# A change to a kernel

A Trainium2 kernel in raw Bass. Each change is traced through the code before it is run; then its result is given, and at the end why.

## The inputs

From the reference program:

~~~python
D_MODEL = 2048
BATCH = 1
SEQ = 128
DEPTH = 2
DEC_BATCH = 1
DEC_SEQ = 128
PAST_LEN = 128
GRID_W = 64
N_MIXERS = 2
N_HEADS = 16
HEAD_DIM = D_MODEL // N_HEADS
NA_ROWS_MAX = 8
NA_COLS = 16
RPB_R = 2 * NA_ROWS_MAX - 1
RPB_C = 2 * NA_COLS - 1
S5_CH = 16
S5_GROUPS = D_MODEL // S5_CH
S5_P = 64
Q_BLOCK = 128
EPS = 1e-6
DT_MIN = 0.001
DT_MAX = 0.1
kernel_name = "hybrid_na_s5_prefix_denoise_step"
_drawn_inputs = setup_inputs
def setup_inputs(seed: int = 0) -> dict:
    key = jax.random.key(seed)
    ks = jax.random.split(key, 32)
    f32 = jnp.float32
    d = D_MODEL
    sd = d ** -0.5
    def nrm(k, shape, s=1.0):
        return jax.random.normal(k, shape, f32) * s
    n_idx = jnp.arange(S5_P, dtype=f32)
    return {
        "x_prompt": nrm(ks[0], (BATCH, SEQ, d)),
        "x_sample": nrm(ks[1], (DEC_BATCH, DEC_SEQ, d)),
        "cache_l0_k": nrm(ks[2], (DEC_BATCH, PAST_LEN, N_HEADS, HEAD_DIM)),
        "cache_l0_v": nrm(ks[3], (DEC_BATCH, PAST_LEN, N_HEADS, HEAD_DIM)),
        "state_l1_s5": nrm(ks[4], (DEC_BATCH, 2, 2, S5_GROUPS, S5_P), 0.5),
        "c": nrm(ks[5], (DEC_BATCH, d)),
        "c_ctx": nrm(ks[6], (d,)),
        "l0_norm_g": 1.0 + nrm(ks[7], (d,), 0.1),
        "l0_w_ada": nrm(ks[8], (d, 3 * d), 0.5 * sd),
        "l0_b_ada": nrm(ks[9], (3 * d,), 0.01),
        "l0_w_in": nrm(ks[10], (d, 4 * d), sd),
        "l0_rpb": nrm(ks[11], (N_HEADS, RPB_R, RPB_C), 0.1),
        "l0_w_out": nrm(ks[12], (d, d), sd),
        "l1_norm_g": 1.0 + nrm(ks[13], (d,), 0.1),
        "l1_w_ada": nrm(ks[14], (d, 3 * d), 0.5 * sd),
        "l1_b_ada": nrm(ks[15], (3 * d,), 0.01),
        "l1_w_in": nrm(ks[16], (d, 2 * d), sd),
        "l1_a_re": -0.5 + nrm(ks[17], (2, S5_GROUPS, S5_P), 0.01),
        "l1_a_im": jnp.pi * n_idx + nrm(ks[18], (2, S5_GROUPS, S5_P), 0.01),
        "l1_log_dt": jax.random.uniform(ks[19], (2, S5_GROUPS), f32,
                                        minval=math.log(DT_MIN), maxval=math.log(DT_MAX)),
        "l1_b_re": nrm(ks[20], (2, S5_GROUPS, S5_P, S5_CH), (2.0 * S5_CH) ** -0.5),
        "l1_b_im": nrm(ks[21], (2, S5_GROUPS, S5_P, S5_CH), (2.0 * S5_CH) ** -0.5),
        "l1_c_re": nrm(ks[22], (2, S5_GROUPS, S5_CH, S5_P), (2.0 * S5_P) ** -0.5),
        "l1_c_im": nrm(ks[23], (2, S5_GROUPS, S5_CH, S5_P), (2.0 * S5_P) ** -0.5),
        "l1_d": nrm(ks[24], (d,)),
        "l1_w_glu": nrm(ks[25], (d, d), sd),
        "l1_b_glu": nrm(ks[26], (d,), 0.01),
        "l1_w_out": nrm(ks[27], (d, d), sd),
        "final_norm_g": 1.0 + nrm(ks[28], (d,), 0.1),
    }
def setup_inputs(seed=0):
    import zlib
    import numpy as np
    out = dict(_drawn_inputs(seed))
    spreads = {}
    factors = {'cache_l0_k': 2.937,
     'l0_b_ada': 4.257,
     'l0_rpb': 64.0,
     'l1_b_ada': 3.047,
     'l1_a_re': 20.615,
     'l1_b_glu': 64.0,
     'l1_c_re': 3.219,
     'l1_c_im': 3.234}
    for name, (base, spread) in spreads.items():
        noise = np.random.default_rng([zlib.crc32(name.encode()), seed]).standard_normal(out[name].shape)
        drawn = base * np.exp(spread * noise) if base else spread * noise
        out[name] = __import__('jax').numpy.asarray(drawn.astype(out[name].dtype))
    for name, factor in factors.items():
        out[name] = (out[name] * factor).astype(out[name].dtype)
    return out
~~~

## The kernel

This version passes the check below. Parts that the changes do not touch are left out, as marked.

~~~python
import math
from contextlib import ExitStack
import concourse.bass as bass
from concourse import mybir
import numpy as np
F32 = mybir.dt.float32
F32R = mybir.dt.float32r
ALU = mybir.AluOpType
ACT = mybir.ActivationFunctionType
AX = mybir.AxisListType.X
P = 128
D = 2048
KT = D // P
NS = 2
BN = 512
CK = 4
NCK = KT // CK
# ... lines 18 to 22 left out
NEG = -1e30
S5G, S5P, S5C = 128, 64, 16
CH = 4
NCH = P // CH
# ... lines 27 to 33 left out
B_IN0, B_OUT0, B_IN1, B_GLU, B_OUT1, B_END = 0, 16, 20, 28, 32, 36
A_EARLY = 8
UB = 2 * NCK
NU = B_END * UB
AHEAD = 3
# ... lines 39 to 46 stand in the diff
ROUND = 1.5 * 2.0 ** 23
# ... lines 48 to 55 stand in the diff
B_PAIR = B_GLU
ORDER_AT = tuple(UB * (B_IN1 + 1 + w) + 4 for w in range(NW))
# ... lines 58 to 81 left out
Y_AT = tuple(x + (4 if w < 2 else 3) for w, x in enumerate(HY_AT))
X_AT = {226: 3, 230: 4, 231: 5, 234: 6, 235: 7}
# ... lines 84 to 93 stand in the diff
    return next(((w, k - x) for w, x in enumerate(starts) if 0 <= k - x < n), None)
def quarters_at(starts, k):
# ... lines 96 to 104 stand in the diff
    return a % 12 >= 8
def fins(b):
    return sum(1 + is_gate(ada_beside(x)) for x in range(b) if ada_beside(x) is not None)
def fin_bank(b):
    return 4 if b == B_IN1 else 7
def ada_order(b):
    return sum(ada_beside(x) is not None for x in range(b))
def build(nc, d):
    with ExitStack() as ctx:
# ... lines 114 to 118 left out
        raw = at("raw", [P, 4, CK * BN], 0)
        whi = at("whi", [P, 4, 2, BN], 32 * K, F32R)
        wlo = at("wlo", [P, 4, 2, 2, BN], 0, F32R)
        araw = at("araw", [P, 2, CK * BN], 64 * K)
        xhi = at("xhi", [P, KT, NS, P], 80 * K, F32R)
        xlo = at("xlo", [P, KT, NS, P], 96 * K, F32R)
        X = at("X", [P, NS, D], 112 * K)
        gate = at("gate", [P, NS, D], 128 * K)
        WA = at("WA", [P, NS, D], 144 * K)
# ... lines 128 to 140 left out
        adasb = at("adasb", [P, 2, BN], m + 10 * K)
# ... lines 142 to 148 left out
        bias_b = at("bias_b", [P, BN], ar + 14 * K)
        kc_b = at("kc_b", [P, BN], ar + 16 * K)
        vc_b = at("vc_b", [P, BN], ar + 18 * K)
# ... lines 152 to 185 left out
        ps = ctx.enter_context(nc.psum_tensor("ps", [P, 8, BN], F32))
        band_d = nc.dram_tensor("band_scratch", (NW, 4, 4, 2, S5C, NDL * S5C), F32).ap()
        bt_d = nc.dram_tensor("btab_scratch", (NW, P, NR * 2 * P), F32).ap()
        ct_d = nc.dram_tensor("ctab_scratch", (NW, P, 4, 2 * CH * GQ * S5C), F32).ap()
        u_d = nc.dram_tensor("u_scratch", (NS * P, D), F32).ap()
# ... lines 191 to 193 left out
        s_const, s_pole, s_x = sem("const_in"), sem("poles_in"), sem("x_in")
        s_parb, s_parc = sem("b_params_in"), sem("c_params_in")
        s_raw = [sem(f"raw_in{i}") for i in range(4)]
        s_araw = [sem(f"araw_in{i}") for i in range(2)]
        s_hi, s_lo, s_wused = sem("w_hi"), sem("w_lo"), sem("w_used")
        s_ada0, s_ada1 = sem("ada_early_used"), sem("ada_used")
        s_cz, s_cond, s_adasb = sem("cond_zero"), sem("cond_ready"), sem("ada_sb")
        s_adaE, s_adaEout = sem("ada_early_fin"), sem("ada_early_out")
        s_adafin, s_adaout, s_bg = sem("ada_fin"), sem("ada_out"), sem("bgate_in")
        s_evA, s_evV = sem("acc_evacuated_act"), sem("acc_evacuated_dve")
        s_tp, s_taff, s_xhi, s_xlo = sem("t_pe"), sem("t_affine"), sem("x_hi"), sem("x_lo")
# ... lines 205 to 207 left out
        s_btm, s_btT, s_bs = sem("b_table"), sem("b_tr"), sem("b_staged")
# ... lines 209 to 211 left out
        s_band, s_bandsb, s_bandd, s_bandout = sem("band_pe"), sem("band_sb"), sem("band_d"), sem("band_stored")
        s_attin, s_kvout = sem("att_in"), sem("kv_out")
        s_qT, s_qTsb, s_kT, s_kTsb = sem("qT_pe"), sem("qT_sb"), sem("kT_pe"), sem("kT_sb")
        s_sc, s_sub, s_prob = sem("scores"), sem("scores_shifted"), sem("probs")
        s_pT, s_pTsb, s_pv, s_og = sem("pT_pe"), sem("pT_sb"), sem("pv"), sem("gated_o")
        s_x2in, s_stat, s_rstd, s_xn = sem("x_again"), sem("square_sums"), sem("rstd"), sem("x_normed")
# ... lines 218 to 234 left out
        def wait_evacuated(eng, b):
            if b < B_OUT0:
                eng.wait_ge(s_evA, NS * (b + 1))
            elif b < B_IN1:
                eng.wait_ge(s_evV, NS * (b - B_OUT0 + 1))
            elif b < B_GLU:
# ... lines 241 to 246 stand in the diff
                n[0] += 1
# ... lines 248 to 251 left out
        def _(sp):
# ... lines 253 to 262 stand in the diff
                        sp.wait_ge(s_bsout[half], 16 * NQ)
                    sp.wait_ge(s_ctout, 16 * NQ)
                    sp.wait_ge(s_bandout, 128 * NW)
                if n >= 4:
# ... lines 267 to 287 stand in the diff
                            sp.wait_ge(s_ada1, n - 1)
                        sp.dma_start(araw[:, n % 2], d["wada"][ada_beside(b), :, c]).then_inc(s_araw[n % 2], 16)
            for c in range(NCK):
                sp.wait_ge(s_fin, c + 1)
                cols = slice(c * BN, (c + 1) * BN)
                sp.dma_start(d["y"][:, :, cols].rearrange("s p c -> p s c"), X[:, :, cols]).then_inc(s_out, 16)
            sp.wait_ge(s_out, 64)
        @block.gpsimd
        def _(pool):
# ... lines 297 to 345 left out
            def store_bands(w):
                pool.wait_ge(s_bandd, 4 * (w + 1))
                for j in range(4):
                    for e in range(2):
                        p0 = 32 * j + 16 * e
                        pool.dma_start(band_d[w, :, j, e].rearrange("q c k -> c q k"),
# ... lines 352 to 384 stand in the diff
                pool.dma_start(X[:, st], d["x"][st]).then_inc(s_x2in, 16)
            quarter(12)
            for i in range(1, 4):
                quarter(12 + i)
                pool.wait_ge(s_adaout, 16 + 2 * i)
                gate_bias(4 + i)
            store_bands(NW - 1)
            for half in range(2):
                pool.wait_ge(s_bsout[half], 16 * NQ)
# ... lines 394 to 476 left out
        def _(pe):
            mm = nc.tensor.matmul
            tr = nc.tensor.transpose
            def ada_chunk(bank, rhs, c):
                for j in range(CK):
                    last = mm(ps[32 * j:32 * j + 32, bank], cT32[:, c * CK + j], rhs[:, j * BN:(j + 1) * BN],
                              start=c == 0, stop=c == NCK - 1)
                return last
            def ada_columns(a, out):
                for i in range(4):
                    last = mm(out[:, 2 * i:2 * i + 2], adasb[:, a % 2, i * P:(i + 1) * P], sel2[:],
                              start=True, stop=True)
# ... lines 489 to 501 stand in the diff
                    for half in range(2):
# ... lines 503 to 512 stand in the diff
                                if n >= 1:
                                    pe.wait_ge(s_bandd, n)
                            for r in range(2):
                                for ri in range(2):
                                    c0 = (2 * r + ri) * P
                                    src = bt[:, ri, 4 * half + 2 * r:4 * half + 2 * r + 2].rearrange("p e c -> p (e c)")
                                    last = tr(ps[:, 5 + half, c0:c0 + P], src, ident[:])
                            last.then_inc(s_btT, 1)
                    if k == units[3]:
# ... lines 522 to 527 stand in the diff
                            for ri in range(2):
                                for j in range(4):
                                    lhs = (bbf, bbb)[half][:, ri, 2 * j:2 * j + 2].rearrange("p e c -> p (e c)")
                                    j0 = (0, 2)[half]
                                    rhs = ce[:, ri, j0:j0 + CH].rearrange("p s (j e) c -> p e s j c", e=2)[:, :, :, j]
                                    out = ps[32 * j:32 * j + 32, 5, half * P:(half + 1) * P]
# ... lines 534 to 545 stand in the diff
                if i in (0, 2):
                    pe.wait_ge(s_xn, 4 * (i // 2) + g // 2 + 1)
                if i == 3:
# ... lines 549 to 559 stand in the diff
                if b in STAGES:
                    pe.wait_ge(s_xlo, TG * STAGES.index(b) + u + 1)
# ... lines 562 to 574 stand in the diff
                for st in range(NS):
                    for h in range(HB):
                        last = tr(ps[:, dst_bank + st, h * P:(h + 1) * P], src[:, st, h * P:(h + 1) * P], ident[:])
# ... lines 578 to 595 stand in the diff
                    pe.wait_ge(s_bs, 2 * (3 * hb + 3))
                    pe.wait_ge(s_attin, 48 * (hb + 1))
                    pe.wait_ge(s_adaout, fins(b))
# ... lines 599 to 622 left out
            def modulation(b, u):
                a0 = ada_beside(b - 1)
                a1 = ada_beside(b)
                if a0 is not None and u == 2:
                    pe.wait_ge(s_adasb, A_EARLY + ada_order(b))
                    if fins(b - 1) > 0:
                        pe.wait_ge(s_adaout, fins(b - 1))
                    if b % 4 == 3 and b < B_OUT0:
                        pe.wait_ge(s_sub, 3 * (b // 4 + 1))
                    elif 4 <= b < B_OUT0:
                        pe.wait_ge(s_pTsb, 3 * (b // 4))
                    if is_gate(a0):
                        last = mm(ps[:, fin_bank(b)], selbc[:, 0], adasb[:, a0 % 2], start=True, stop=True)
                    else:
                        last = ada_columns(a0, ps[:, fin_bank(b)])
                    last.then_inc(s_adafin, 1)
                if a0 is not None and u == 4 and is_gate(a0):
                    pe.wait_ge(s_adaout, fins(b - 1) + 1)
                    mm(ps[:, fin_bank(b)], selbc[:, 1], adasb[:, a0 % 2], start=True, stop=True).then_inc(s_adafin, 1)
                if a1 is not None and u % 4 == 3:
                    for c in (u // 2 - 1, u // 2):
# ... lines 644 to 650 stand in the diff
                if w == 0:
                    pe.wait_ge(s_adaout, fins(B_END))
# ... lines 653 to 699 left out
            def s5_beside(k):
# ... lines 701 to 706 left out
                if k == Y_AT[NW - 1] + 4:
                    pe.wait_ge(s_scan, NW)
                    pe.wait_ge(s_ysb, 4 * NW)
# ... lines 710 to 715 stand in the diff
                    pe.wait_ge(s_og, 8)
                if u == 0 and b == B_IN1:
                    pe.wait_ge(s_bandd, NQ)
                    pe.wait_ge(s_bs, 2 * NQ)
                if u == 0 and b == B_GLU:
# ... lines 721 to 727 stand in the diff
                    transposed(stage(k), g)
                unit(k, b, u)
# ... lines 730 to 735 stand in the diff
        def _(act):
            af = nc.scalar.activation
            act.wait_ge(s_const, 16 * 6)
            act.wait_ge(s_cz, 1)
            af(cT32[:, :, 0:NS], condT[:], ACT.Silu).then_inc(s_cond, 1)
            def square_sums(src, c, junk, before):
                for st in range(NS):
                    if before + st > 0:
                        act.wait_ge(s_stat, before + st)
                    af(junk(st), src[:, st, c * BN:(c + 1) * BN], ACT.Square,
                       accum_out=stat[:, 24 + NS * c + st:25 + NS * c + st]).then_inc(s_stat, 1)
            def junk_bank(st):
# ... lines 748 to 750 left out
            def scale_rows(i, src, dst):
                act.wait_ge(s_rstd, 2 * i + 1)
                af(stat[:, 8 * i + 4:8 * i + 6], stat[:, 8 * i + 2:8 * i + 4], ACT.Sqrt).then_inc(s_stat, 1)
                act.wait_ge(s_rstd, 2 * i + 2)
                for c in range(NCK):
                    cols = slice(c * BN, (c + 1) * BN)
                    for st in range(NS):
                        last = af(dst[:, st, cols], src[:, st, cols], ACT.Copy, scale=stat[:, 8 * i + 6 + st:8 * i + 7 + st])
                    last.then_inc(s_xn, 1)
            act.wait_ge(s_pole, 16 * 3)
            af(tmp[:, 3], tmp[:, 0], ACT.Exp).then_inc(s_exp, 1)
            act.wait_ge(s_ang, 1)
# ... lines 763 to 771 stand in the diff
                    for half in range(2):
                        if k == units[1] + half:
                            if n >= 1:
                                act.wait_ge(s_bsout[half], 16 * n)
                            act.wait_ge(s_btT, 2 * n + half + 1)
                            af(bs[:, half].rearrange("p x c -> p (x c)"), ps[:, 5 + half], ACT.Copy).then_inc(s_bs, 1)
                            c0 = (n % 4 * 2 + half) * BN
                            act.wait_ge(s_bs, 2 * n + half + 1)
                            act.dma_start(bt_d[n // 4, :, c0:c0 + BN], bs[:, half].rearrange("p x c -> p (x c)")).then_inc(s_bsout[half], 16)
                    if k == units[3]:
# ... lines 782 to 784 left out
                        bank = ps[:, 5]
# ... lines 786 to 806 stand in the diff
                act.wait_ge(s_tp, n + 1)
                done = TG // 2 * (i // 2) + g // 2 + 1
# ... lines 809 to 827 stand in the diff
                    if j == 0:
                        act.wait_ge(s_qT, hb)
                    elif j == 1:
# ... lines 831 to 836 left out
                        act.wait_ge(s_og, 2 * hb)
# ... lines 838 to 851 stand in the diff
                if (j, u) == (3, 1):
                    for i in range(3):
                        act.wait_ge(s_sub, 3 * hb + i + 1)
                        af(pr[:, i], pr[:, i], ACT.Exp).then_inc(s_prob, 1)
# ... lines 856 to 861 left out
            def s5_ordered(w):
# ... lines 863 to 865 left out
                for e in range(2):
                    dst = u2p[:].rearrange("p v (e t c) -> p v e t c", e=2, t=CH)[:, :, e]
                    af(dst, u2[:, :, e].rearrange("p t (v c) -> p v t c", c=S5C), ACT.Copy).then_inc(s_u2p, 1)
            def s5_transposed(w, i):
                act.wait_ge(s_uT, 2 * w + i + 1)
                dst = utf[:, w].rearrange("p (g v) m -> p v g m", g=2)[:, 4 * i:4 * i + 4]
# ... lines 872 to 902 left out
            def s5_outputs(w, q):
# ... lines 904 to 908 left out
                dst = ys[:, :, 64 * q:64 * q + 64].rearrange("p t (r c) -> p t r c", r=4)
# ... lines 910 to 917 left out
            def s5_beside(k):
# ... lines 919 to 929 left out
                if k == Y_AT[NW - 1] + 4:
# ... lines 931 to 959 stand in the diff
                        if w >= 2:
                            act.wait_ge(s_ubout[w % 2], 32 * (w // 2))
                        for st in range(NS):
                            af(ub[w % 2][:, st], ps[:, 2 * (b % 2) + st], ACT.Copy).then_inc(s_evA, 1)
# ... lines 964 to 974 left out
                    if b == B_IN1 - 1:
                        act.wait_ge(s_stat, 17)
                        scale_rows(1, X, WA)
                    if B_GLU <= b < B_OUT1:
                        for st in range(NS):
                            n = NS * (b - B_GLU) + st
                            act.wait_ge(s_evV, NS * (B_IN1 - B_OUT0) + n + 1)
# ... lines 982 to 988 stand in the diff
            scale_rows(2, X, WA)
        @block.vector
        def _(dve):
# ... lines 992 to 1106 left out
            def shift_or_scale(src, lay, a0, kt0, nk, done):
                nb = (nk + 3) // 4
                for isc in range(2):
                    a = a0 + 4 * isc
                    if src[isc] is None:
                        continue
                    val = src[isc]
                    bias = bT[:, a:a + nb].rearrange("p a i -> p (a i)").unsqueeze(2).to_broadcast([P, nk, NS])
                    if isc == 0:
                        last = tt(shT[:, lay, kt0:kt0 + nk], val, bias, ALU.add)
                    else:
                        t = modt[:, 0:nk * NS].rearrange("p (k s) -> p k s", s=NS)
                        seq(tt(t, val, bias, ALU.add))
# ... lines 1120 to 1134 stand in the diff
                lay = i // 2
                dve.wait_ge(s_tp, n + 1)
# ... lines 1137 to 1149 stand in the diff
            def over_keys(x):
                return x.unsqueeze(2).to_broadcast([P, HB, P])
# ... lines 1152 to 1180 left out
            def modulation(b, u):
                a0 = ada_beside(b - 1)
                if a0 is None or not (u == 3 or u == 5 and is_gate(a0)):
                    return
                part = (u - 3) // 2
                dve.wait_ge(s_adafin, fins(b - 1) + part + 1)
                i = a0 % 4
                if is_gate(a0):
                    dve.wait_ge(s_bg, 16 * (4 * (a0 // 12) + i + 1))
                    if a0 >= 12:
                        wait_evacuated(dve, b - 1)
                    tt(gate[:, part, i * BN:(i + 1) * BN], ps[:, fin_bank(b)], bgate[:], ALU.add).then_inc(s_adaout, 1)
                else:
                    val = ps[:, fin_bank(b), 0:4 * NS].rearrange("p (k s) -> p k s", s=NS)
                    scale = a0 % 12 >= 4
                    shift_or_scale((None, val) if scale else (val, None), a0 // 12, a0 - 4 * scale, 4 * i, 4, s_adaout)
# ... lines 1197 to 1229 left out
            def s5_beside(k):
                for due in SCAN.get(k, ()):
                    scan(*due)
# ... lines 1233 to 1249 stand in the diff
                    if w == 0:
                        wait_evacuated(dve, B_GLU - 1)
                    dve.wait_ge(s_yin[w], 16)
# ... lines 1253 to 1261 stand in the diff
                            dve.wait_ge(s_x2in, 32)
                        residual(b, 0, pr)
                    if b == B_IN1 - 1:
                        mean_squares(1)
                    if B_GLU <= b < B_OUT1:
                        c0 = (b - B_GLU) * BN
                        dve.wait_ge(s_wused, k + 1)
# ... lines 1269 to 1277 left out
                        for st in range(NS):
                            n = NS * (b - B_GLU) + st
                            dve.wait_ge(s_gsig, n + 1)
                            g_ = WA[:, st, c0:c0 + BN]
                            tt(g_, g_, tg[:, 2 + st], ALU.mult).then_inc(s_g, 1)
                    if b == B_OUT1:
# ... lines 1284 to 1290 stand in the diff
                                modulated(i, g)
                        for g in range(AHEAD):
                            low(i, g)
            mean_squares(2)
            for c in range(NCK):
                cols = slice(c * BN, (c + 1) * BN)
# ... lines 1297 to 1342 left out
    bias = np.where(ok[None], i["l0_rpb"][:, dr, dc], f(NEG))
# ... lines 1344 to 1350 left out
    st = i["state_l1_s5"][0].reshape(2, 2, NW, 2, NR, S5P)
# ... lines 1352 to 1369 left out
~~~

## The check

Each version is built for the chip and then run in the instruction-level simulator with its race detector on. The run must end, and the outputs must be finite and agree with the reference within bounds. A version can fail by a data race, a semaphore race, a deadlock, NaN or inf, wrong values, a read of memory that it has not written, or a refusal by the build. The simulator fills memory that was never written with NaN and refuses most reads of bytes that still belong to an earlier tile.

## Change 1, to the kernel above

~~~diff
--- before.py
+++ after.py
@@ -39,8 +39,10 @@
 TG = KT // 2
 STAGES = (B_IN0, B_OUT0, B_IN1, B_GLU, B_OUT1)
 def table_units(n):
+    if n < 3:
+        return ((4, 6, 8, 10, 11), (12, 14, 14, 19, 20), (17, 21, 21, 27, 28))[n]
     if n < 12:
-        steps = ((1, 3, 4, 7, 8), (11, 14, 15, 17, 18), (18, 21, 22, 27, 28))[n % 3] if n else (4, 6, 7, 9, 10)
+        steps = ((1, 3, 4, 7, 8), (11, 14, 15, 17, 18), (18, 21, 22, 27, 28))[n % 3]
         return tuple(UB * 4 * (n // 3) + u for u in steps)
     steps = ((2, 5, 6, 8, 9), (9, 11, 12, 14, 15), (16, 18, 19, 21, 22), (23, 25, 26, 28, 29))[n - 12]
     return tuple(UB * B_OUT0 + u for u in steps)
@@ -48,8 +50,8 @@
 TWO_PI_HI = 6.28125
 TWO_PI_LO = 2 * math.pi - TWO_PI_HI
 def ada_beside(b):
-    if 0 <= b < 12:
-        return 8 + b
+    if 2 <= b < 14:
+        return 8 + b - 2
     if B_OUT0 <= b < B_OUT0 + 4:
         return 20 + b - B_OUT0
     return None
@@ -84,10 +86,15 @@
 YZ_AT = (230, 231, 235, 236)
 BT_FROM = 84
 def place(k):
-    j = k - UB * B_PAIR
-    if 0 <= j < 2 * UB:
-        return B_PAIR + j // 2 % 2, 2 * (j // 4) + j % 2
+    for first in (B_IN0, B_PAIR):
+        j = k - UB * first
+        if 0 <= j < 2 * UB:
+            return first + j // 2 % 2, 2 * (j // 4) + j % 2
     return k // UB, k % UB
+def w_slot(g):
+    if g < 8:
+        return g % 2, g // 2 + 1
+    return ((g + 2) % 4, 8 + (g - 8) // 4 + 1) if g % 4 < 2 else ((g + 2) % 4, 4 + (g - 10) // 4 + 1)
 def c_slot(n):
     return (n % 2, n // 2 + 1) if n < 8 else (n % 4, n // 4 + (3 if n % 4 < 2 else -1))
 def s5_at(starts, n, k):
@@ -96,9 +103,15 @@
     return [(w, q) for w, x in enumerate(starts) for q in range(4) if x + (q // 2 if w == NW - 1 else q) == k]
 def ahead(k):
     b, u = k // UB, k % UB
+    if k < 2 * UB:
+        return ()
     if b in (B_PAIR, B_PAIR + 1):
         return (X_AT[k],) if k in X_AT else ()
     return (u + AHEAD,) if b in STAGES and u + AHEAD < TG else ()
+def q_at(hb):
+    return (1, 3) if hb else (2, 1)
+def k_at(hb):
+    return (2, 3) if hb else (2, 2)
 def stage(k):
     return max(i for i, b in enumerate(STAGES) if UB * b <= k)
 def is_gate(a):
@@ -241,6 +254,11 @@
                 eng.wait_ge(s_evA, NS * (B_OUT0 + b - B_IN1 + 1))
             else:
                 eng.wait_ge(s_evV, NS * (B_IN1 - B_OUT0 + b - B_GLU + 1))
+        def x_bank(n):
+            return 5 + (n % 2 if n < TG else n % 3)
+        def early_slot(e):
+            i = e % 4
+            return (raw[:, 2 + i], s_raw[2 + i]) if i < 2 else (araw[:, i - 2], s_araw[i - 2])
         def chain(eng, s):
             n = [0]
             def mark(ins):
@@ -253,10 +271,6 @@
             for name, dst in (("condT", condT), ("ident", ident), ("selbc", selbc),
                               ("sel2", sel2), ("bT", bT), ("gT", gT)):
                 sp.dma_start(dst[:], d[name]).then_inc(s_const, 16)
-            for e in range(A_EARLY * NCK):
-                if e >= 4:
-                    sp.wait_ge(s_ada0, e - 3)
-                sp.dma_start(raw[:, e % 4], d["wada"][e // NCK, :, e % NCK]).then_inc(s_raw[e % 4], 16)
             def b_table_quarter(n):
                 if n == 0:
                     for half in range(2):
@@ -267,21 +281,32 @@
                     sp.wait_ge(s_S, n - 3)
                 sp.dma_start(btab[:, n % 4].rearrange("p r i c -> p (r i c)"),
                              bt_d[n // 4, :, n % 4 * 4 * 2 * P:(n % 4 + 1) * 4 * 2 * P]).then_inc(s_bt[n % 4], 16)
-            for c in range(2):
-                sp.dma_start(araw[:, c], d["wada"][ada_beside(0), :, c]).then_inc(s_araw[c], 16)
             for g in range(B_END * NCK):
                 b, u = place(2 * g)
                 c = u // 2
                 for n in range(NQ):
                     if g == (BT_FROM if n < 4 else (S_AT[n // 4 - 1] + n % 4 + 8) // 2):
                         b_table_quarter(n)
-                if g < 4:
-                    sp.wait_ge(s_ada0, A_EARLY * NCK - 3 + g)
-                else:
+                if g < 8 and g % 2 == 0:
+                    for e in range(8 * c, 8 * c + 8):
+                        if e >= 4:
+                            sp.wait_ge(s_ada0, e - 3)
+                        dst, landed = early_slot(e)
+                        sp.dma_start(dst, d["wada"][c + 4 * (e // 4 % 2), :, e % 4]).then_inc(landed, 16)
+                if 2 <= g < 8:
+                    sp.wait_ge(s_wused, 2 * (g - 1))
+                elif 8 <= g < 10:
+                    sp.wait_ge(s_ada0, A_EARLY * NCK - 3 + g - 8)
+                elif g >= 10:
                     sp.wait_ge(s_wused, 2 * (g - 3))
-                sp.dma_start(raw[:, g % 4], d["w"][b, :, c]).then_inc(s_raw[g % 4], 16)
+                slot = w_slot(g)[0]
+                sp.dma_start(raw[:, slot], d["w"][b, :, c]).then_inc(s_raw[slot], 16)
+                if g == 2 * UB // 2 + 1:
+                    for c in range(2):
+                        sp.wait_ge(s_ada0, A_EARLY * NCK - 1 + c)
+                        sp.dma_start(araw[:, c], d["wada"][ada_beside(2), :, c]).then_inc(s_araw[c], 16)
                 b, half = (g // NCK - 1, 1) if g % NCK == 1 else (g // NCK, 0)
-                if g % 2 == 1 and (b, half) > (0, 0) and ada_beside(b) is not None:
+                if g % 2 == 1 and (b, half) > (2, 0) and ada_beside(b) is not None:
                     for c in (2 * half, 2 * half + 1):
                         n = NCK * ada_order(b) + c
                         if n >= 2:
@@ -352,33 +377,38 @@
                                        bands[p0:p0 + 16, :, e].rearrange("p q k c -> p q (k c)")).then_inc(s_bandout, 16)
             def gate_bias(i):
                 pool.dma_start(bgate[:], d["bgate"][i].partition_broadcast(P)).then_inc(s_bg, 16)
+            def attention_inputs(hb):
+                for name, dst in (("bias", bias_b), ("kcT", kc_b), ("vc", vc_b)):
+                    pool.dma_start(dst[:], d[name][hb]).then_inc(s_attin, 16)
             gate_bias(0)
             b_inputs(0)
             c_inputs(0)
             for hb in range(NH // HB):
                 if hb >= 1:
                     pool.wait_ge(s_pv, hb)
-                for name, dst in (("bias", bias_b), ("kcT", kc_b), ("vc", vc_b)):
-                    pool.dma_start(dst[:], d[name][hb]).then_inc(s_attin, 16)
-                if hb == 1:
-                    pool.wait_ge(s_adaout, 6)
-                    gate_bias(3)
+                    attention_inputs(hb)
                 if hb == 2:
                     pool.wait_ge(s_adaout, 8)
                     gate_bias(4)
                 quarter(3 * hb)
+                if hb == 0:
+                    pool.wait_ge(s_wused, 12)
+                    attention_inputs(hb)
+                if hb == 1:
+                    pool.wait_ge(s_adaout, 4)
+                    gate_bias(2)
                 quarter(3 * hb + 1)
+                if hb == 1:
+                    pool.wait_ge(s_adaout, 6)
+                    gate_bias(3)
                 pool.wait_ge(s_evA, NS * (4 * hb + 2))
                 pool.dma_start(d["new_k"][:, hb * BN:(hb + 1) * BN], qkvz[:, 1, 0]).then_inc(s_kvout, 16)
-                if hb == 0:
-                    pool.wait_ge(s_adaout, 2)
-                    gate_bias(1)
                 quarter(3 * hb + 2)
                 pool.wait_ge(s_evA, NS * (4 * hb + 3))
                 pool.dma_start(d["new_v"][:, hb * BN:(hb + 1) * BN], qkvz[:, 2, 0]).then_inc(s_kvout, 16)
                 if hb == 0:
-                    pool.wait_ge(s_adaout, 4)
-                    gate_bias(2)
+                    pool.wait_ge(s_adaout, 2)
+                    gate_bias(1)
             pool.wait_ge(s_og, 8)
             pool.wait_ge(s_kvout, 16 * 8)
             for st in range(NS):
@@ -489,13 +519,28 @@
                 return last
             pe.wait_ge(s_const, 16 * 6)
             pe.wait_ge(s_cond, 1)
-            def ada_early(a):
-                if a >= 2:
-                    pe.wait_ge(s_adasb, a - 1)
-                for c in range(NCK):
-                    pe.wait_ge(s_raw[c], 16 * (a + 1))
-                    last = ada_chunk(4 if a % 2 == 0 else 1, raw[:, c], c)
-                    last.then_inc(s_ada0, 1)
+            def ada_early(c, j):
+                for i in (j, j + 1):
+                    half, part = i // NCK, i % NCK
+                    if part == 0 and 2 * c + half > 0:
+                        pe.wait_ge(s_adasb, 2 * c + half)
+                    src, landed = early_slot(8 * c + i)
+                    pe.wait_ge(landed, 16 * (2 * c + half + 1))
+                    ada_chunk(4, src, part).then_inc(s_ada0, 1)
+            def early_columns(c):
+                if c >= 1:
+                    pe.wait_ge(s_adaEout, c)
+                pe.wait_ge(s_adasb, 2 * c + 2)
+                for half in range(2):
+                    last = ada_columns(half, ps[:, 7, 16 * c + 8 * half:16 * c + 8 * half + 8])
+                last.then_inc(s_adaE, 1)
+            def early_tiles(c):
+                for g in (2 * c, 2 * c + 1):
+                    if c == 2:
+                        pe.wait_ge(s_bs, g - 3)
+                    if g == 6:
+                        pe.wait_ge(s_bandd, 1)
+                    transposed(0, g)
             def tables(k):
                 for n in range(NQ):
                     units = table_units(n)
@@ -503,10 +548,10 @@
                         if k == units[1] + half:
                             if half == 0:
                                 pe.wait_ge(s_btm, 2 * (n + 1))
-                                pe.wait_ge(s_xlo, TG * (1 + n // 12))
+                                pe.wait_ge(s_xlo, TG * (1 + n // 12) if n else TG // 2)
                                 if n >= 3:
                                     pe.wait_ge(s_og, 2 * min(n // 3, 4))
-                                if n < 12 and n % 3 == 1:
+                                if 3 <= n < 12 and n % 3 == 1:
                                     pe.wait_ge(s_qTsb, 2 * (n // 3 + 1))
                                 if n < 12 and n % 3 == 2:
                                     pe.wait_ge(s_kTsb, 2 * (n // 3 + 1))
@@ -522,6 +567,8 @@
                         pe.wait_ge(s_ctm, 2 * (n + 1))
                         pe.wait_ge(s_ends, n + 1)
                         pe.wait_ge(s_bs, 2 * n + 1)
+                        if n == 1:
+                            pe.wait_ge(s_kTsb, 2)
                         if n < 12 and n % 3 == 2:
                             pe.wait_ge(s_sub, 3 * (n // 3 + 1))
                         for half in range(2):
@@ -534,12 +581,6 @@
                                     last = mm(out.rearrange("p (e s c) -> p e s c", e=2, c=S5C), lhs, rhs,
                                               start=ri == 0, stop=ri == 1)
                         last.then_inc(s_band, 1)
-            for a in range(A_EARLY):
-                ada_early(a)
-                pe.wait_ge(s_adasb, a + 1)
-                last = ada_columns(a, ps[:, 0, 8 * a:8 * a + 8])
-            last.then_inc(s_adaE, 1)
-            pe.wait_ge(s_adaEout, 1)
             def transposed(i, g):
                 n = TG * i + g
                 src = (WA, WA, WA, Y, WA)[i]
@@ -549,11 +590,13 @@
                     pe.wait_ge(s_yin[g // 2], 16)
                 if i == 4:
                     pe.wait_ge(s_g, 2 * (g // 2 + 1))
-                if g >= AHEAD:
+                if i == 0 and g >= 2:
+                    pe.wait_ge(s_xlo, g - 1)
+                if i >= 1 and g >= AHEAD:
                     pe.wait_ge(s_xlo, n - AHEAD + 1)
                 for k in range(2):
                     for st in range(NS):
-                        last = tr(ps[:, 5 + n % 3, (2 * k + st) * P:(2 * k + st + 1) * P],
+                        last = tr(ps[:, x_bank(n), (2 * k + st) * P:(2 * k + st + 1) * P],
                                   src[:, st, (2 * g + k) * P:(2 * g + k + 1) * P], ident[:])
                 last.then_inc(s_tp, 1)
             def unit(k0, b, u):
@@ -562,13 +605,13 @@
                 if u == 0 and b >= 2:
                     wait_evacuated(pe, b - 2)
                 pe.wait_ge(s_lo, k0 + 1)
-                s = k0 % 4
+                s, slot = k0 % 4, w_slot(k0 // 2)[0]
                 for k in range(2):
                     kt = 2 * u + k
                     for st in range(NS):
                         acc = ps[:, 2 * (b % 2) + st]
                         mm(acc, xhi[:, kt, st], whi[:, s, k], start=kt == 0, stop=False)
-                        mm(acc, xhi[:, kt, st], wlo[:, k0 // 2 % 4, k0 % 2, k], start=False, stop=False)
+                        mm(acc, xhi[:, kt, st], wlo[:, slot, k0 % 2, k], start=False, stop=False)
                         last = mm(acc, xlo[:, kt, st], whi[:, s, k], start=False, stop=kt == KT - 1)
                 last.then_inc(s_wused, 1)
             def q_or_k(src, dst_bank, s):
@@ -578,18 +621,19 @@
                 last.then_inc(s, 1)
             def attention(hb, b, u):
                 j = b % 4
-                if (j, u) == (1, 3):
+                if (j, u) == q_at(hb):
                     wait_evacuated(pe, 4 * hb)
                     pe.wait_ge(s_bandd, 3 * hb + 1)
-                    pe.wait_ge(s_bs, 2 * (3 * hb + 1))
+                    pe.wait_ge(s_bs, 2 * (3 * hb + 1) if hb else 4)
                     if hb >= 1:
                         pe.wait_ge(s_og, 2 * hb)
                     q_or_k(qkvz[:, 0], 5, s_qT)
-                if (j, u) == (2, 3):
+                if (j, u) == k_at(hb):
                     wait_evacuated(pe, 4 * hb + 1)
                     pe.wait_ge(s_qTsb, 2 * (hb + 1))
-                    pe.wait_ge(s_bandd, 3 * hb + 2)
-                    pe.wait_ge(s_bs, 2 * (3 * hb + 2))
+                    if hb >= 1:
+                        pe.wait_ge(s_bandd, 3 * hb + 2)
+                        pe.wait_ge(s_bs, 2 * (3 * hb + 2))
                     q_or_k(qkvz[:, 1], 5, s_kT)
                 if (j, u) == (2, 7):
                     pe.wait_ge(s_kTsb, 2 * (hb + 1))
@@ -644,7 +688,7 @@
                         if c == 0:
                             pe.wait_ge(s_adasb, A_EARLY + ada_order(b))
                         n = NCK * ada_order(b) + c
-                        pe.wait_ge(s_araw[n % 2], 16 * (n // 2 + 1))
+                        pe.wait_ge(s_araw[n % 2], 16 * (A_EARLY + n // 2 + 1))
                         ada_chunk(4, araw[:, n % 2], c).then_inc(s_ada1, 1)
             def s5_transposed(w):
                 pe.wait_ge(s_u2p, 2 * (w + 1))
@@ -710,6 +754,10 @@
                     for ri in range(2):
                         last = tr(ps[:, 4, ri * P:(ri + 1) * P], fs[:, ri], ident[:])
                     last.then_inc(s_fsT, 1)
+            for j in range(0, 2 * NCK, 2):
+                ada_early(0, j)
+            early_tiles(0)
+            early_columns(0)
             for k in range(NU):
                 b, u = place(k)
                 if u == 0 and b == B_OUT0:
@@ -721,7 +769,7 @@
                     pe.wait_ge(s_uTsb, 2 * NW)
                     pe.wait_ge(s_Ssb, 4 * 4 * NW)
                     pe.wait_ge(s_ysb, 8)
-                if u == 0 and b in STAGES:
+                if u == 0 and b in STAGES[1:]:
                     for g in range(AHEAD):
                         transposed(STAGES.index(b), g)
                 for g in ahead(k):
@@ -730,6 +778,13 @@
                 if b < B_OUT0:
                     attention(b // 4, b, u)
                 tables(k)
+                if k < UB * 2 - 4:
+                    c = k // 4 + 1
+                    if k % 4 == 3:
+                        early_tiles(c)
+                    ada_early(c, k % 4 * 2)
+                    if k % 4 == 3:
+                        early_columns(c)
                 modulation(b, u)
                 s5_beside(k)
         @block.scalar
@@ -763,9 +818,11 @@
             af(tmp[:, 5], tmp[:, 4], ACT.Exp)
             af(tmp[:, 9], tmp[:, 8], ACT.Sin)
             af(tmp[:, 10], tmp[:, 8], ACT.Sin, scale=0.5).then_inc(s_mag, 1)
-            def adasb_early(a):
-                act.wait_ge(s_ada0, NCK * (a + 1))
-                af(adasb[:, a % 2], ps[:, 4 if a % 2 == 0 else 1], ACT.Copy).then_inc(s_adasb, 1)
+            def adasb_early(c, half):
+                act.wait_ge(s_ada0, NCK * (2 * c + half + 1))
+                if c >= 1:
+                    act.wait_ge(s_adaE, c)
+                af(adasb[:, half], ps[:, 4], ACT.Copy).then_inc(s_adasb, 1)
             def tables(k):
                 for n in range(NQ):
                     units = table_units(n)
@@ -786,21 +843,18 @@
                         af(bands[:, n % 4, :, CH - 1:NDL], bank[:, 0:P].rearrange("p (e k c) -> p e k c", e=2, c=S5C), ACT.Copy)
                         af(bands[:, n % 4, :, 0:CH - 1], bank[:, P:2 * P].rearrange("p (e k c) -> p e k c", e=2, c=S5C)[
                             :, :, 0:CH - 1], ACT.Copy).then_inc(s_bandsb, 1)
-            for a in range(A_EARLY):
-                adasb_early(a)
-                if a == 2:
-                    act.wait_ge(s_x, 32)
-                    for c in range(NCK):
-                        square_sums(WA, c, junk_bank, NS * c)
-                if a == 3:
-                    act.wait_ge(s_stat, 8)
-                    scale_rows(0, WA, WA)
+            act.wait_ge(s_x, 32)
+            for c in range(NCK):
+                square_sums(WA, c, junk_bank, NS * c)
+            act.wait_ge(s_stat, 8)
+            scale_rows(0, WA, WA)
             def split(k):
                 g = k // 2
-                act.wait_ge(s_raw[g % 4], 16 * (A_EARLY * NCK // 4 + g // 4 + 1))
+                slot, loads = w_slot(g)
+                act.wait_ge(s_raw[slot], 16 * loads)
                 if k >= 4:
                     act.wait_ge(s_wused, k - 3)
-                src = raw[:, g % 4, (k % 2) * 2 * BN:(k % 2 + 1) * 2 * BN]
+                src = raw[:, slot, (k % 2) * 2 * BN:(k % 2 + 1) * 2 * BN]
                 af(whi[:, k % 4].rearrange("p k c -> p (k c)"), src, ACT.Copy).then_inc(s_hi, 1)
             def high(i, g):
                 n = TG * i + g
@@ -809,19 +863,19 @@
                 if i in (0, 2) and g % 2 == 0:
                     act.wait_ge(s_taff, done)
                 elif i in (0, 2):
-                    if g == 1:
-                        act.wait_ge(s_adaEout, 1)
-                        if i == 2:
-                            act.wait_ge(s_adaout, fins(B_OUT0))
+                    if i == 0:
+                        act.wait_ge(s_adaEout, g // 2 + 1)
+                    if i == 2 and g == 1:
+                        act.wait_ge(s_adaout, fins(B_OUT0))
                     for k in range(2):
                         for st in range(NS):
                             kt = 2 * g + k
-                            x = ps[:, 5 + n % 3, (2 * k + st) * P:(2 * k + st + 1) * P]
+                            x = ps[:, x_bank(n), (2 * k + st) * P:(2 * k + st + 1) * P]
                             last = af(x, x, ACT.Identity, bias=shT[:, i // 2, kt, st:st + 1],
                                       scale=gsT[:, i // 2, kt, st:st + 1])
                     last.then_inc(s_tact, 1)
                     act.wait_ge(s_tact, done)
-                af(xhi[:, 2 * g:2 * g + 2].rearrange("p k s c -> p (k s c)"), ps[:, 5 + n % 3], ACT.Copy).then_inc(s_xhi, 1)
+                af(xhi[:, 2 * g:2 * g + 2].rearrange("p k s c -> p (k s c)"), ps[:, x_bank(n)], ACT.Copy).then_inc(s_xhi, 1)
             def evacuate_in0(b):
                 hb, j = b // 4, b % 4
                 if hb >= 1:
@@ -838,14 +892,14 @@
                 for st in range(NS):
                     af(qkvz[:, j, st], ps[:, 2 * (b % 2) + st], ACT.Silu if j == 3 else ACT.Copy).then_inc(s_evA, 1)
             def attention(hb, j, u):
-                if (j, u) == (1, 3):
+                if (j, u) == q_at(hb):
                     act.wait_ge(s_qT, hb + 1)
                     if hb >= 1:
                         act.wait_ge(s_sc, hb)
                         act.wait_ge(s_pv, hb)
                     for st in range(NS):
                         af(qT[:, st], ps[:, 5 + st], ACT.Copy, scale=QSCALE).then_inc(s_qTsb, 1)
-                if (j, u) == (2, 3):
+                if (j, u) == k_at(hb):
                     act.wait_ge(s_kT, hb + 1)
                     for st in range(NS):
                         af(kT[:, st], ps[:, 5 + st], ACT.Copy).then_inc(s_kTsb, 1)
@@ -931,29 +985,41 @@
                     act.wait_ge(s_fsT, 1)
                     act.wait_ge(s_y, 4 * NW)
                     af(fso[:].rearrange("p i c -> p (i c)"), ps[:, 4, 0:2 * P], ACT.Copy).then_inc(s_fso, 1)
-            for k in range(-4, NU):
-                if k + 4 < NU:
+            def tiles_and_splits(c):
+                for g in (2 * c, 2 * c + 1):
+                    high(0, g)
+                for k in range(4 * c, 4 * c + 4):
+                    split(k)
+            adasb_early(0, 0)
+            adasb_early(0, 1)
+            tiles_and_splits(0)
+            for k in range(NU):
+                if 12 <= k < NU - 4:
                     split(k + 4)
-                b, u = place(k) if k >= 0 else (-1, UB + k)
+                b, u = place(k)
                 for g in ahead(k):
                     high(stage(k), g)
-                if k >= 0 and u == 0 and ada_beside(b - 1) is not None:
+                if k < 2 * UB - 4 and k % 2 == 1:
+                    adasb_early(k // 4 + 1, k // 2 % 2)
+                if u == 0 and ada_beside(b - 1) is not None:
                     a = ada_beside(b - 1)
                     act.wait_ge(s_ada1, NCK * ada_order(b))
                     if ada_order(b) > 2:
                         act.wait_ge(s_adafin, fins(b - 1))
                     af(adasb[:, a % 2], ps[:, 4], ACT.Copy).then_inc(s_adasb, 1)
-                if 0 <= b < B_OUT0:
+                if b < B_OUT0:
                     attention(b // 4, b % 4, u)
                 tables(k)
                 s5_beside(k)
+                if k < 2 * UB - 4 and k % 4 == 3:
+                    tiles_and_splits(k // 4 + 1)
                 if k + 1 == UB * B_OUT1:
                     for g in range(AHEAD):
                         high(STAGES.index(b + 1), g)
                 if u == UB - 1:
-                    if 0 <= b < B_GLU and not B_OUT0 <= b < B_IN1:
+                    if b < B_GLU and not B_OUT0 <= b < B_IN1:
                         act.wait_ge(s_wused, k + 1)
-                    if 0 <= b < B_OUT0:
+                    if b < B_OUT0:
                         evacuate_in0(b)
                     if B_IN1 <= b < B_IN1 + NW:
                         w = b - B_IN1
@@ -982,7 +1048,7 @@
                             if n >= 2:
                                 act.wait_ge(s_g, n - 1)
                             af(tg[:, 2 + st], tg[:, st], ACT.Sigmoid).then_inc(s_gsig, 1)
-                    if k + 1 in (UB * B_IN0, UB * B_OUT0, UB * B_IN1, UB * B_GLU):
+                    if k + 1 in (UB * B_OUT0, UB * B_IN1, UB * B_GLU):
                         for g in range(AHEAD):
                             high(STAGES.index((k + 1) // UB), g)
             act.wait_ge(s_stat, 26)
@@ -1120,15 +1186,12 @@
                         gain = gT[:, lay, kt0:kt0 + nk].unsqueeze(2).to_broadcast([P, nk, NS])
                         last = nc.vector.scalar_tensor_tensor(gsT[:, lay, kt0:kt0 + nk], t, 1.0, gain, ALU.add, ALU.mult)
                 last.then_inc(done, 1)
-            dve.wait_ge(s_adaE, 1)
-            cols = [ps[:, 0, 32 * i:32 * i + 32].rearrange("p (k s) -> p k s", s=NS) for i in range(2)]
-            shift_or_scale(cols, 0, 0, 0, KT, s_adaEout)
-            dve.wait_ge(s_adaEout, 1)
             def split(k):
                 g = k // 2
+                slot = w_slot(g)[0]
                 dve.wait_ge(s_hi, k + 1)
-                src = raw[:, g % 4, (k % 2) * 2 * BN:(k % 2 + 1) * 2 * BN]
-                tt(wlo[:, g % 4, k % 2].rearrange("p k c -> p (k c)"), src,
+                src = raw[:, slot, (k % 2) * 2 * BN:(k % 2 + 1) * 2 * BN]
+                tt(wlo[:, slot, k % 2].rearrange("p k c -> p (k c)"), src,
                    whi[:, k % 4].rearrange("p k c -> p (k c)").bitcast(F32), ALU.subtract).then_inc(s_lo, 1)
             def modulated(i, g):
                 n = TG * i + g
@@ -1137,13 +1200,13 @@
                 for k in range(2):
                     for st in range(NS):
                         kt = 2 * g + k
-                        x = ps[:, 5 + n % 3, (2 * k + st) * P:(2 * k + st + 1) * P]
+                        x = ps[:, x_bank(n), (2 * k + st) * P:(2 * k + st + 1) * P]
                         last = ts(x, x, gsT[:, lay, kt, st:st + 1], shT[:, lay, kt, st:st + 1], ALU.mult, ALU.add)
                 last.then_inc(s_taff, 1)
             def low(i, g):
                 n = TG * i + g
                 dve.wait_ge(s_xhi, n + 1)
-                tt(xlo[:, 2 * g:2 * g + 2].rearrange("p k s c -> p (k s c)"), ps[:, 5 + n % 3],
+                tt(xlo[:, 2 * g:2 * g + 2].rearrange("p k s c -> p (k s c)"), ps[:, x_bank(n)],
                    xhi[:, 2 * g:2 * g + 2].rearrange("p k s c -> p (k s c)").bitcast(F32), ALU.subtract).then_inc(s_xlo, 1)
             def by_head(x):
                 return x.rearrange("p (h c) -> p h c", h=HB)
@@ -1233,17 +1296,27 @@
                     for w, step in due:
                         if step == NCH - 1:
                             scanned(w)
-            for k in range(-4, NU):
-                if k + 4 < NU:
+            def tiles_and_splits(c):
+                dve.wait_ge(s_adaE, c + 1)
+                cols = [ps[:, 7, 16 * c + 8 * i:16 * c + 8 * i + 8].rearrange("p (k s) -> p k s", s=NS) for i in range(2)]
+                shift_or_scale(cols, 0, c, 4 * c, 4, s_adaEout)
+                dve.wait_ge(s_adaEout, c + 1)
+                modulated(0, 2 * c)
+                for g in (2 * c, 2 * c + 1):
+                    low(0, g)
+                for k in range(4 * c, 4 * c + 4):
+                    split(k)
+            tiles_and_splits(0)
+            for k in range(NU):
+                if 12 <= k < NU - 4:
                     split(k + 4)
-                b, u = place(k) if k >= 0 else (-1, UB + k)
+                b, u = place(k)
                 for g in ahead(k):
                     i = stage(k)
                     if i in (0, 2) and g % 2 == 0:
                         modulated(i, g)
                     low(i, g)
-                if k >= 0:
-                    modulation(b, u)
+                modulation(b, u)
                 s5_beside(k)
                 if k in YZ_AT:
                     w = YZ_AT.index(k)
@@ -1253,9 +1326,11 @@
                     cols = slice(w * BN, (w + 1) * BN)
                     tt(WA[:, :, cols], WA[:, :, cols], Y[:, :, cols], ALU.mult).then_inc(s_yz, 1)
                     dve.wait_ge(s_yz, w + 1)
-                if 0 <= b < B_OUT0:
+                if b < B_OUT0:
                     attention(b // 4, b % 4, u)
                 tables(k)
+                if k < 2 * UB - 4 and k % 4 == 3:
+                    tiles_and_splits(k // 4 + 1)
                 if u == UB - 1:
                     if B_OUT0 <= b < B_IN1:
                         if b == B_OUT0:
@@ -1284,7 +1359,7 @@
                         dve.wait_ge(s_back, 32)
                     if b >= B_OUT1:
                         residual(b, 1, tg)
-                    if k + 1 in (UB * B_IN0, UB * B_OUT0, UB * B_IN1, UB * B_GLU):
+                    if k + 1 in (UB * B_OUT0, UB * B_IN1, UB * B_GLU):
                         i = STAGES.index((k + 1) // UB)
                         if i in (0, 2):
                             for g in range(0, AHEAD, 2):
~~~

### Trace

1. The diff, in its order.
- `table_units`: steps for n=0,1,2 change.
- `ada_beside`: range becomes 2 <= b < 14.
- `place`: also interleaves B_IN0 and the block after it. `w_slot` is new. `ahead` is empty for k < 2*UB. `q_at`/`k_at` are new.
- `x_bank` and `early_slot` are new (PSUM banks 5 to 7; raw[2:4] and araw).
- SP: early ada loads move into the weight loop, with new `s_ada0`/`s_wused` waits.
- Pool: attention inputs and gate biases move.
- PE: `ada_early`, `early_columns` (bank 7), `early_tiles`; table waits; wlo slot; q/k positions; `s_araw` counts; a block added at the end of each early k.
- ACT: `adasb_early`, `tiles_and_splits`, and a new order inside the k loop.
- DVE: `tiles_and_splits` with per-quarter `shift_or_scale`.

2. Weight slots. `w_slot` gives g=0..7 slots 0,1 with loads 1..4. g=8 gives slot 2 with 9 loads, g=10 gives slot 0 with 5, g=12 gives slot 2 with 10. Early e=0..31 puts eight loads on each of raw[2], raw[3], araw[0], araw[1], so 8+1=9 and 4+1=5 match, and `16 * (A_EARLY + n // 2 + 1)` matches for araw.
Reuse: g=2 waits `s_wused` 2, which is both units of g=0. g=10 waits 14, the units of g=6. g=8 waits `s_ada0` 29, which covers e=28. The wlo array shares bytes with raw slot by slot, and split writes the same slot it read, so the counts hold.

3. Early loads on SP. At g=0, e=4..7 wait for `s_ada0` 1..4; PE reaches 8 before its k loop. At g=2, e=12..15 wait for 9..12. PE provides these at k=0 and k=1 using e=8..11, whose own waits are 5..8. The w loads of g=0 and g=1 are issued ahead of these waits, so units 0 to 3 are fed. No cycle at this stage.

4. Bank 7 and shift/scale. `early_columns(c)` writes columns 16c to 16c+15 after `s_adaEout` reaches c, and DVE reads them after `s_adaE` reaches c+1. `shift_or_scale(cols, 0, c, 4 * c, 4, ...)` indexes bT at c and c+4, which are the a values loaded by `c+4*(e//4%2)`. DVE and PE alternate in bank 7.

5. Tile banks. `x_bank` uses 5 and 6 for n < 8; tile g waits `s_xlo` g-1, the low of tile g-2 in the same bank. Tables n=0 use banks 5 and 6 at k=6 and 7, behind `s_xlo` 4. Band n=0 uses bank 5 at k=10; the unit at k=8 has u=4 and has already waited for `s_xlo` 5, so tile 4 is drained.

6. First trips of the k loop, with UB=8, so the early block covers k < 12. At k=0..3, c=1. ACT at k=1 runs `adasb_early(1, 0)`, waiting for `s_ada0` 12, which PE reaches at k=1. PE at k=2 waits `s_adasb` 3, given by that copy. ACT at k=3 waits for 16. PE at k=3 runs `early_tiles(1)` first; tiles 2 and 3 wait `s_xlo` 1 and 2, already provided by the tiles of c=0. Then `ada_early(1, 6)` brings 16. This trip closes.

7. Middle trip, k=7, c=2: can PE pass `early_tiles(2)`? In the order of the code, PE does
`if k % 4 == 3: early_tiles(c)` and only then `ada_early(c, k % 4 * 2)`.
Inside, `if c == 2: pe.wait_ge(s_bs, g - 3)`: tile 4 needs `s_bs` 1, tile 5 needs `s_bs` 2.
`s_bs` is incremented in ACT's `tables`, at `if k == units[1] + half`. `table_units(0)` is (4, 6, 8, 10, 11), so half 0 runs at k=6 and half 1 at k=7. The count 2 therefore needs ACT to execute `tables(7)` for n=0, half 1; n=1 does not start this step until k=14.

8. What stands ahead of `tables(7)` on ACT? The loop has, earlier in the body,
`if k < 2 * UB - 4 and k % 2 == 1: adasb_early(k // 4 + 1, k // 2 % 2)`.
At k=7 that is `adasb_early(2, 1)`, which begins with `act.wait_ge(s_ada0, NCK * (2 * c + half + 1))` = 4*6 = 24.
PE's count of `s_ada0`: 8 after the preamble, 16 after c=1, then 18, 20, 22 after k=4, 5, 6. The last two come from `ada_early(2, 6)` at k=7, giving 24. That call stands behind `early_tiles(2)` in PE's stream.

9. The cycle: PE at k=7 waits for `s_bs` 2 with `s_ada0` at 22. ACT at k=7 waits for `s_ada0` 24 with `s_bs` at 1. Each increment stands behind the other's wait. Could another engine supply one? `s_ada0` rises only in PE's `ada_early`. The ACT line `act.wait_ge(s_bs, 2 * n + half + 1)` directly after its own copy shows that `s_bs` counts these copies. Each engine has its own instruction stream with its own program counter, as the Trainium skill's architecture page states, so a blocked wait holds back what follows in that stream. SP cannot help: the early loads for e=22 and 23 wait for `s_ada0` 19 and 20, already met.

10. Is k=7 reached at all? PE at k=4..6 needs `s_lo` up to 7, provided by `tiles_and_splits(1)` at k=3. `ada_early(2, 4)` waits `s_adasb` 5, from ACT at k=5, where `s_ada0` 20 is met. The w loads of g=2 and g=3 wait `s_wused` 2 and 4. The bs copy of half 0 at k=6 needs `s_btT` 1, whose visible waits are `s_btm` 2 and `s_xlo` 4. The lines producing `s_btm` are left out; a stall there would end the same way.

11. Remaining places. At k=11, tile 6 waits `s_bandd` 1; whether that hangs on ACT's `tables(11)` is not traced here, and ACT's `adasb_early(3, 1)` before it waits for `s_ada0` 32, which PE raises only after `early_tiles(3)`. If it does, the same crossing appears a second time. No space grows, and no ordering hole was found in steps 2 to 5.

12. Forecast: PE and ACT block each other in the first pair of blocks at k=7 on every schedule, since both waits sit in fixed program order. Nothing certain was found ahead of it, so the run should stop in a deadlock.

Verdict before the run: it deadlocks (chance of passing: 3 in 100).

### Result

The version deadlocked.

~~~text
DeadlockException: Deadlock detected!
simulate(): machine quiescent with 8 timeline(s) still parked — deadlock:
  Core 0: PE waits for ACT, ACT waits for PE.
  Core 0: PE is stuck at I-1676 (EventSemaphore, just before kernel.py:599): b_staged (Sem139) is 1 and must be >= 2. ACT I-7742 (Activation, kernel.py:834) would add 1, but comes 2 instructions after I-7739, where ACT is stuck; 30 more instructions would add to it.
  Core 0: ACT is stuck at I-7739 (EventSemaphore, just before kernel.py:825): ada_early_used (Sem114) is 22 and must be >= 24. PE I-1685 (Matmult, kernel.py:512) would add 1, but comes 8 instructions after I-1676, where PE is stuck; 9 more instructions would add to it.
  Core 0: PL is stuck at I-691 (DMACopy, kernel.py:367): c_table (Sem142) is 0 and must be >= 2. DVE I-9658 (TensorTensor, kernel.py:1152) would add 1, but comes 17 instructions after I-9631, where DVE is stuck; 31 more instructions would add to it.
  Core 0: SP is stuck at I-189 (DMACopy, kernel.py:295): ada_early_used (Sem114) is 22 and must be >= 23. PE I-1685 (Matmult, kernel.py:512) would add 1, but comes 8 instructions after I-1676, where PE is stuck; 9 more instructions would add to it.
  Core 0: DVE is stuck at I-9631 (TensorTensor, kernel.py:1182): ada_early_fin (Sem119) is 2 and must be >= 3. PE I-1700 (Matmult, kernel.py:517) would add 1, but comes 21 instructions after I-1676, where PE is stuck; 1 more instruction would add to it.
~~~

## Trying a fix

Steps 7 to 9 found this fault. PE waits for b_staged 2 in `early_tiles(2)` with ada_early_used at 22; ACT waits for 24 in `adasb_early(2, 1)` with b_staged at 1. `ada_early(2, 6)` is put ahead of the tiles, as the preamble orders it; step 11's crossing at k=11, if there is one, closes likewise.

~~~diff
--- before.py
+++ after.py
@@ -781,8 +781,7 @@
                 if k < UB * 2 - 4:
                     c = k // 4 + 1
+                    ada_early(c, k % 4 * 2)
                     if k % 4 == 3:
                         early_tiles(c)
-                    ada_early(c, k % 4 * 2)
-                    if k % 4 == 3:
                         early_columns(c)
                 modulation(b, u)
~~~

At k=7 PE raises `s_ada0` to 24 before its wait for `s_bs`, so ACT reaches its table copy; at k=11 it raises 32 before waiting for `s_bandd`. The moved matmuls use bank 4, the tiles banks 5 and 6, and every count and wait stays. Loads e=22 and 23 need only counts 19 and 20. The risk is a second fault after k=7, in left-out table, Pool or attention lines that the deadlock kept from running. Chance of passing: 82 in 100.

The patched version passed the check.

The run confirms that sending `ada_early` ahead of `early_tiles` ends the deadlock and that no second fault follows in the check; the patched version was not run on a chip. The patch cures the fault: no wait or count changes and the interleaving stays. In PE's stream, the tiles at k=3, 7 and 11 now stand behind that trip's ada chunks. That k=11 really crossed was not tested; the copy it hangs on lies partly in left-out lines.

## Why change 1 failed

The rule is that two streams must not each hold, behind its own wait, the increment that the other waits for. It follows from the fixed order of each stream in the code. Before the change all early ada chunks ran ahead of the k loop, so no wait of theirs stood between table copies and tiles.

A chip would hang too; the Trainium skill's hang guide lists unsatisfiable semaphore waits as a cause.

The trace in hindsight. Steps 7 to 9 decided it, and their counts recompute to the message.

Step 11's second crossing, "hangs on ACT's `tables(11)`", rests on left-out lines. The printed ACT condition is `if k == units[3]:`, which for n=0 is 10; lines between it and the copy are left out, so whether the copy runs at 10 or 11 is not printed. The failing run stopped before k=11. The patched version cannot have this crossing, since `ada_early(3, 6)` now precedes `early_tiles(3)`.

Step 10 left the producer of `s_btm` open. The result settles it: `b_staged` reached 1, so half 0 was copied at k=6.

To carry over. When a change interleaves waits of two engines inside one software loop, list the order of waits and increments in each engine's stream, and check that no increment that one engine needs stands, in the other's stream, behind a wait that can only be met after that increment, whether directly or through a third engine.
